# A change to a kernel

A Trainium2 kernel in Tile. Each change is traced through the code before it is run; then its result is given, and at the end why.

## The inputs

From the reference program:

~~~python
D_MODEL = 2048
BATCH = 1
SEQ = 256
DEPTH = 2
GRID_W = 64
CTX_LEN = 256
HEAD_DIM = 128
N_GROUPS = 4
GROUP_HEADS = D_MODEL // (N_GROUPS * HEAD_DIM)
GROUP_WIDTH = GROUP_HEADS * HEAD_DIM
MIX_WIDTH = N_GROUPS * GROUP_WIDTH
KV_HEADS = 2
KV_WIDTH = KV_HEADS * HEAD_DIM
DIFF_DIM = HEAD_DIM // 2
WINDOW = 128
Q_BLOCK = 128
NA_WIN_H = 8
NA_WIN_W = 16
NA_COL_BLOCK = 16
NA_KEY_COLS = NA_COL_BLOCK + NA_WIN_W
ROPE_THETA = 10000.0
EPS = 1e-6
NEG_INF = -1e30
IN_SIZES = (GROUP_WIDTH, GROUP_WIDTH, GROUP_WIDTH,
            GROUP_WIDTH, KV_WIDTH, KV_WIDTH,
            GROUP_WIDTH, GROUP_WIDTH, GROUP_WIDTH,
            GROUP_WIDTH, KV_WIDTH, KV_WIDTH,
            MIX_WIDTH)
IN_WIDTH = sum(IN_SIZES)
DEPTH_2 = 1
CHUNK = 64
N_META = 16
D_SSM = D_MODEL // 2
SSM_GROUP = 16
N_SSM_GROUPS = D_SSM // SSM_GROUP
SSM_STATE = 64
DT_MIN = 1e-3
DT_MAX = 1e-1
MLA_HEADS = 8
QK_NOPE = 128
QK_ROPE = 64
V_HEAD = 128
Q_LORA = 512
KV_LORA = 256
ROPE_BASE = 10000.0
def setup_inputs(seed=0):
    out = dict(first_inputs(seed))
    for name, value in second_inputs(seed + 1).items():
        if name != "x":
            out[name + "_2"] = value
    return out
def setup_inputs(seed=0):
    import zlib
    import numpy as np
    out = dict(_drawn_inputs(seed))
    spreads = {}
    factors = {'win_sink': 8.0,
     'qk_q_norm_g': 8.0,
     'qk_k_norm_g': 6.682,
     'lam_re_2': 162.552,
     'lam_im_2': 23.048,
     'log_dt_2': 21.616,
     'b_re_2': 8.0,
     'b_im_2': 8.0,
     'c_re_2': 8.0,
     'c_im_2': 8.0}
    for name, (base, spread) in spreads.items():
        noise = np.random.default_rng([zlib.crc32(name.encode()), seed]).standard_normal(out[name].shape)
        drawn = base * np.exp(spread * noise) if base else spread * noise
        out[name] = __import__('jax').numpy.asarray(drawn.astype(out[name].dtype))
    for name, factor in factors.items():
        out[name] = (out[name] * factor).astype(out[name].dtype)
    return out
~~~

## The kernel

This version passes the check below. Parts that the changes do not touch are left out, as marked.

~~~python
import math
from collections import deque
from contextlib import ExitStack
import numpy as np
import concourse.bass as bass
import concourse.tile as tile
from concourse import mybir
from concourse._compat import with_exitstack
F32 = mybir.dt.float32
F32R = mybir.dt.float32r
I32 = mybir.dt.int32
AF = mybir.ActivationFunctionType
ALU = mybir.AluOpType
AX = mybir.AxisListType
ADD, SUB, MUL, MAX = ALU.add, ALU.subtract, ALU.mult, ALU.max
# ... lines 16 to 19 left out
PITCH = 516
LAT, CTX = 2, 258
HD_SCALE = 128 ** -0.5
DIFF_SCALE = 64 ** -0.5
# ... lines 24 to 26 left out
def _win_blocks():
# ... lines 28 to 32 left out
    p = lambda key, b, i=0: (key, _r(b + 256 * i, b + 256 * i + 256))
# ... lines 34 to 46 left out
WIN = _win_blocks()
HEAD0 = {"A": 0, "B": 4, "N": 8, "D": 12}
G_M = {"A": 0, "B": 1, "N": 2, "D": 3}
def _pack(w, kk, cols):
# ... lines 51 to 53 left out
    for k0 in range(0, K, kk):
        u = t[k0:k0 + kk][:, :, cols].transpose(1, 0, 2)
        out.append(np.ascontiguousarray(u).reshape(-1))
# ... lines 57 to 70 left out
def _pack_parts(w, parts, cols):
# ... lines 72 to 74 left out
    for kk in parts:
        u = t[k0:k0 + kk][:, :, cols].transpose(1, 0, 2)
        out.append(np.ascontiguousarray(u).reshape(-1))
        k0 += kk
    return out
def _layout2(i):
# ... lines 81 to 113 left out
    for nm, key in (("mixg", "mix_norm_2"), ("qag", "q_a_norm_2"), ("kvg", "kv_a_norm_2"), ("ong", "out_norm_ssm_2"),
                    ("oag", "out_norm_attn_2"), ("ffng", "ffn_norm_2"), ("dsk", "d_skip_2"), ("bglu", "b_glu_2"), ("convb", "conv_b_2")):
        g[nm] = _cols(i[key][0])
# ... lines 117 to 124 left out
    for v, key in enumerate(("c_re_2", "c_im_2")):
        c = i[key][0]
# ... lines 127 to 167 left out
def _layout(i):
# ... lines 169 to 172 left out
    for l in range(2):
        units = []
        for key, cols in WIN:
# ... lines 176 to 181 left out
    g["postg"] = _cols(i["post_norm_g"])
# ... lines 183 to 196 left out
def program(ctx: ExitStack, tc: tile.TileContext, A, stop=None):
    nc = tc.nc
    V, S, P, T, SY = nc.vector, nc.scalar, nc.gpsimd, nc.tensor, nc.sync
    ctx.enter_context(tc.manual_schedule())
    const = ctx.enter_context(tc.tile_pool(name="const", bufs=1))
    wp = ctx.enter_context(tc.tile_pool(name="wp", bufs=2))
# ... lines 203 to 205 left out
    def cst(name, shape, src=None, eng=None):
        t = const.tile(list(shape), F32, name=name)
        if src is not None:
            (eng or S).dma_start(out=t, in_=A[src])
# ... lines 210 to 213 left out
    class Stream:
        RB, HB = 5, 5
        def __init__(self):
            self.seq, self.raw, self.hl = [], {}, {}
            self.loaded = self.high_n = self.low_n = self.used = 0
        def add(self, key, name, u0, n, size=512):
            for u in range(n):
                self.seq.append((key, name, u0 * 65536 + u * 128 * size, size))
        def add_sizes(self, key, name, off, sizes):
            for z in sizes:
                self.seq.append((key, name, off, z))
                off += 128 * z
            return off
        def load_to(self, n):
            while self.loaded < min(n, len(self.seq)):
                j = self.loaded
                _, name, off, size = self.seq[j]
                t = wp.tile([128, 512], F32, tag="raw", name="raw", bufs=self.RB)
                SY.dma_start(out=t[:, :size], in_=A[name][off:off + 128 * size].rearrange("(p f) -> p f", p=128))
                self.raw[j] = t
                self.loaded += 1
        def high_to(self, n):
            while self.high_n < min(n, len(self.seq)):
                j = self.high_n
                self.load_to(j + 1)
                size = self.seq[j][3]
                h = wp.tile([128, 512], F32R, tag="wh", name="wh", bufs=self.HB)
                S.copy(out=h[:, :size], in_=self.raw[j][:, :size])
                self.hl[j] = h
                self.high_n += 1
        def low_to(self, n):
            self.high_to(n)
            while self.low_n < min(n, len(self.seq)):
                j = self.low_n
                size = self.seq[j][3]
                r, h = self.raw.pop(j), self.hl[j]
                lo = wp.tile([128, 512], F32R, tag="wl", name="wl", bufs=self.HB)
                V.tensor_sub(lo[:, :size], r[:, :size], h[:, :size].bitcast(F32))
                self.hl[j] = (h, lo)
                self.low_n += 1
        def take(self, key, n, width):
            self.low_to(self.used + n)
            self.high_to(self.used + self.HB)
            out = []
            for _ in range(n):
                j = self.used
                assert self.seq[j][0] == key, (self.seq[j], key)
                size = self.seq[j][3]
                self.used += 1
                h, lo = self.hl.pop(j)
                for k in range(size // width):
                    out.append((h[:, k * width:(k + 1) * width], lo[:, k * width:(k + 1) * width]))
            return out
        def ahead(self, n):
            self.low_to(self.used - n + self.HB)
            self.load_to(self.low_n + self.RB)
# ... lines 270 to 275 left out
    W = Stream()
    class Pipe:
        def __init__(self):
            self.wait, self.act, self.go = deque(), [], True
        def add(self, g):
            self.wait.append(g)
# ... lines 282 to 289 left out
        def pre(self):
            for g in list(self.act):
                self._run(g)
        def post(self):
            for g in list(self.act):
                self._run(g)
            while self.wait and self.go:
                g = self.wait.popleft()
                self.act.append(g)
                self.go = False
                self._run(g)
        def busy(self):
            return bool(self.wait or self.act)
    pipe, vp = Pipe(), Pipe()
    pend = []
    def evacs():
        while pend:
            pend.pop(0)()
    def pre():
        pipe.pre()
        vp.pre()
    def post():
        pipe.post()
        vp.post()
    def idle():
        evacs()
        pre()
        post()
    def drain(*pipes):
        evacs()
        while any(p.busy() for p in pipes):
            idle()
    lock = {"X": False}
    def hold(name="X"):
        while lock[name]:
            yield
            yield
        lock[name] = True
    def mm3(out, wh, wl, ah, al, start, stop):
        T.matmul(out, wh, ah, start=start, stop=False)
        T.matmul(out, wh, al, start=False, stop=False)
        T.matmul(out, wl, ah, start=False, stop=stop)
    def split(h, lo, src):
        S.copy(out=h, in_=src)
        V.tensor_tensor(out=lo, in0=src, in1=h.bitcast(F32), op=SUB)
    def gsplit(h, lo, src, g):
        S.activation(out=h, in_=src, func=AF.Copy, scale=g)
        V.scalar_tensor_tensor(out=lo, in0=src, scalar=g, in1=h.bitcast(F32), op0=MUL, op1=SUB)
    def pair(key, nk, act_, ranges, evac, before=None):
# ... lines 339 to 341 left out
        while k0 < nk:
            nu = min(2, (nk - k0 + 1) // 2)
            evacs()
            if before:
                before(k0)
            w = W.take(key, nu, 256)
            pre()
            W.ahead(nu)
            products(ps, w, act_, ranges, k0, nk, lambda t, k: t[:, k, :])
            k0 += len(w)
            post()
        pend.append(lambda: evac(ps))
# ... lines 354 to 364 left out
    postg = cst("postg", [128, 2, 16], "postg")
# ... lines 366 to 368 left out
    mod = [const.tile([128, 2, 48], F32, name=f"mod{l}") for l in range(2)]
    gsc = const.tile([128, 2, 16], F32, name="gsc")
    gpo = const.tile([128, 2, 16], F32, name="gpo")
# ... lines 372 to 377 left out
    hb = const.tile([128, 16, PITCH], F32, name="hb")
    sm = ctx.enter_context(tc.tile_pool(name="sm", bufs=6))
    def small(name, n, bufs=6):
# ... lines 381 to 383 left out
    def rstd_of(pst, n, dim, name, bufs=2):
# ... lines 385 to 387 left out
        P.tensor_tensor(out=r, in0=v, in1=mhalf[:, :n], op=ALU.pow)
        return r
    def rstd_row(tag, acc, n, dim, out, first=0):
        tiles, t = [], 0
        while t < n:
            w = min(128, n - t) if t or not first else first
            tiles.append((t, w))
            t += w
        pst = ps_(tag)
        for i, (t, w) in enumerate(tiles):
            colsum(pst, i, acc[:, t:t + w], w)
        yield
        v, r = small("rv", 4, 1), small("rr", 4, 1)
        for w in sorted({w for _, w in tiles}):
# ... lines 402 to 404 left out
            P.tensor_tensor(out=r[:w, c], in0=v[:w, c], in1=mhalf[:w, c], op=ALU.pow)
# ... lines 406 to 410 left out
        S.copy(out=out, in_=psb[:, :n])
    def run_now(g):
        for _ in g:
# ... lines 414 to 418 left out
    aw = b1.enter_context(tc.tile_pool(name="aw", bufs=2))
    nH = act.tile([128, 16, 512], F32R, name="nH")
    nL = act.tile([128, 16, 512], F32R, name="nL")
    N_ = (nH, nL)
    rope = act.tile([128, 4, 256], F32, name="rope")
    S.dma_start(out=rope, in_=A["rope"])
    win = act.tile([128, 2, 128], F32, name="win")
    S.dma_start(out=win, in_=A["win"])
    nam = act.tile([128, 256], F32, name="nam")
    S.dma_start(out=nam, in_=A["na"])
    def t2k(name="t2"):
        return aw.tile([128, 512], F32, tag="t2", name=name, bufs=3)
    def p2k(name="P"):
        return aw.tile([128, 512], F32, tag="P", name=name, bufs=3)
    FULL, LATC, CTXC = (0, 512), (0, 256), (256, 512)
    DUO = 0, 4
    for l in range(2):
        if l == 1:
            for i in range(3):
                W.add((1, "c") + WIN[i][0], "win1", 8 * i, 8)
        if l == 0:
            for j in range(4):
                for i in DUO:
                    W.add((0,) + WIN[i][0], "win0", 8 * i + 2 * j, 2)
        for i, (key, _) in enumerate(WIN):
            if l or i not in DUO:
                W.add((l,) + key, f"win{l}", 8 * i, 8)
        for m in range(8 if l else 5):
            W.add((l, "o", m), f"wout{l}", 8 * m, 8)
        if l == 0:
            for c in "cl":
                for m in range(5, 8):
                    W.add((0, "o" + c, m), "wout0", 8 * m, 8)
    for p in (0, 1, 4, 5, 6, 7, 2, 3):
        W.add(("in2", p), "win2", 8 * p, 4 if p == 7 else 8)
    for p in range(6):
        W.add(("qb", p), "wqb", 2 * p, 2)
    for p in range(4):
        W.add(("kvb", p), "wkvb", 2 * p, 2)
    for p in range(8):
        W.add(("ob", p), "wob", 4 * p, 4)
    for p in range(4):
        W.add(("glu", p), "wglu", 4 * p, 4)
    for p in range(8):
        W.add(("oa", p), "woa", 4 * p, 4)
    for part, (a, b) in enumerate(((0, FA), (FA, 43))):
        for m in range(a, b):
            W.add(("up", m), "wup", 8 * m, 8)
        off = 0
        for p in range(8):
            off = W.add_sizes(("dn", part, p), ("wda", "wdb")[part], off, [256 * z for z in _kparts(b - a)])
    cs = const.tile([128, 16, 2], F32, name="cs")
    th = t2k("th")[:, :32]
    cT = p2k("cT")[:, :32].rearrange("p (k v) -> p k v", v=2)
    SY.dma_start(out=cT, in_=A["cT"])
    thv = th.rearrange("p (k v) -> p k v", v=2)
    S.activation(out=thv, in_=cT, func=AF.Tanh, scale=0.5)
    V.scalar_tensor_tensor(out=cs, in0=thv, scalar=1.0, in1=cT, op0=ADD, op1=MUL)
    V.tensor_scalar(cs, cs, 0.5, None, op0=MUL)
    def mod_acc(acc, v, k, w, first):
        if first:
            V.tensor_scalar(acc, w, cs[:, k, v:v + 1], None, op0=MUL)
        else:
            V.scalar_tensor_tensor(out=acc, in0=w, scalar=cs[:, k, v:v + 1], in1=acc, op0=MUL, op1=ADD)
# ... lines 483 to 485 left out
    def slots():
        while True:
            for tag, n in (("kk", 2), ("kk", 2), ("qq", 2), ("qq", 2), ("vh", 4), ("vl", 4)) + (("kp", 1), ("kp", 1), ("acc0", 1), ("acc1", 1), ("mraw", 1), ("mraw", 1)):
# ... lines 489 to 491 left out
    slot = slots()
    def mod_load(q):
        out = [next(slot) for _ in range(16)]
        k = 0
        while k < 16:
            t, j = out[k]
            n = 1
            while k + n < 16 and n < 4 and out[k + n][0] is t:
                n += 1
            SY.dma_start(out=t[:, j:j + n, :], in_=mod_src(0, q, k, n))
            k += n
        return [t[:, j, :] for t, j in out]
    fins = []
    def mod_first(q, steps):
        raw = mod_load(q)
# ... lines 507 to 513 stand in the diff
                    S.activation(out=acc[v], in_=raw[0], func=AF.Copy, scale=cs[:, 0, v:v + 1])
            elif k in on_pe:
                T.matmul(ps[:2, :], cs[:, k, :], raw[k], start=(k == on_pe[0]), stop=False)
            else:
                for v in range(2):
                    mod_acc(acc[v], v, k, raw[k], False)
            if k == 2 and fins:
                fins.pop(0)()
            elif k > 2:
                next(steps, None)
        for v in range(2):
            T.matmul(ps[:2, :], sel[:, v, :], acc[v], start=False, stop=(v == 1))
        row = aw.tile([2, 512], F32, tag="sqa", name="row", bufs=1)
        S.copy(out=row, in_=ps[:2, :])
        def finish():
# ... lines 529 to 531 left out
            V.tensor_tensor(out=mod[0][:, :, 4 * q:4 * q + 4].rearrange("p v j -> p j v"),
# ... lines 533 to 536 left out
        fins.append(finish)
    def mod_later(l, q, vs):
# ... lines 539 to 544 left out
        acc = {v: aw.tile([128, 512], F32, tag=f"acc{v}", name="acc", bufs=1) for v in vs}
        for k in range(16):
            w = raws.pop(k)
            for v in vs:
                mod_acc(acc[v], v, k, w, k == 0)
# ... lines 550 to 554 left out
                    yield
                    yield
                    yield from hold()
                else:
                    yield
        pt = ps_("X")
        for v in vs:
            for j in range(4):
                T.matmul(pt[:, 4 * v + j:4 * v + j + 1], acc[v][:, j * 128:(j + 1) * 128], ones[:, 0:1], start=True, stop=True)
        yield "go"
        for v in vs:
            V.tensor_tensor(out=mod[l][:, v, 4 * q:4 * q + 4], in0=pt[:, 4 * v:4 * v + 4], in1=bmod[:, l, 4 * q:4 * q + 4], op=ADD)
        lock["X"] = False
    def gains(l, k0, k1, vs=slice(0, 2)):
        V.scalar_tensor_tensor(out=gsc[:, vs, k0:k1], in0=mod[l][:, vs, 16 + k0:16 + k1], scalar=1.0,
                               in1=preg[:, l, k0:k1].unsqueeze(1).to_broadcast([128, vs.stop - vs.start, k1 - k0]), op0=ADD, op1=MUL)
    def norm_in(k):
        t = t2k("nrm")
        for v, c in enumerate((LATC, CTXC)):
            S.activation(out=t[:, c[0]:c[1]], in_=hb[:, k, 2 + c[0]:2 + c[1]], func=AF.Identity,
                         scale=gsc[:, v, k:k + 1], bias=mod[0][:, v, k:k + 1])
        split(nH[:, k, :], nL[:, k, :], t)
# ... lines 577 to 594 stand in the diff
    mod_first(0, none)
    for k in range(4):
        SY.dma_start(out=hb[:, 4 * k:4 * k + 4, 2:514], in_=A["xc"][:, 4 * k:4 * k + 4, :])
    W.load_to(4)
    xacc, xacc2 = p2k("xacc"), p2k("xacc2")
    for k in range(16):
        xs = hb[:, k, 2:514]
        if k < 2:
            S.activation(out=(xacc, xacc2)[k], in_=xs, func=AF.Square)
        else:
            sq = t2k("sq")
            S.activation(out=sq, in_=xs, func=AF.Square)
            if k % 3 == 1:
                P.tensor_tensor(out=xacc2, in0=xacc2, in1=sq, op=ADD)
            else:
                V.tensor_tensor(out=xacc, in0=xacc, in1=sq, op=ADD)
    V.tensor_tensor(out=xacc, in0=xacc, in1=xacc2, op=ADD)
    rb = p2k("rb")
    run_now(rstd_row("O", xacc, 512, D, rb))
    for k in range(16):
        P.tensor_tensor(out=hb[:, k, 2:514], in0=hb[:, k, 2:514], in1=rb, op=MUL)
    for j in range(3):
        steps = first_steps(j)
        mod_first(5 + j, steps)
        mod_first(1 + j, steps)
        run_now(steps)
        W.load_to(4 * j + 8)
    fins.pop(0)()
    run_now(first_steps(3))
    def dump_split(h, lo, dst):
        o = t2k("dbg")
        V.tensor_tensor(out=o[:, :h.shape[1]], in0=h.bitcast(F32), in1=lo.bitcast(F32), op=ADD)
        SY.dma_start(out=dst, in_=o[:, :h.shape[1]])
    if stop == "n0":
# ... lines 629 to 633 left out
    lamt, pr = p2k("lamt"), p2k("lamp")
    lamt = lamt.rearrange("p (l i d) -> p l i d", l=2, i=4)
    pr = pr[:, :256].rearrange("p (l i d) -> p l i d", l=2, i=2)
    S.dma_start(out=lamt, in_=A["lam"])
    V.tensor_tensor(out=pr, in0=lamt[:, :, 0::2, :], in1=lamt[:, :, 1::2, :], op=MUL)
    sm4 = small("lam4", 4, 1)
    sm4v = sm4.rearrange("p (l i) -> p l i", i=2)
    V.tensor_reduce(out=sm4v, in_=pr, axis=AX.X, op=ADD)
    S.activation(out=sm4, in_=sm4, func=AF.Exp)
    for l in range(2):
        li = 0.8 - 0.6 * math.exp(-0.3 * l)
        V.tensor_tensor(out=lamc[:, l, 0:1], in0=sm4v[:, l, 1:2], in1=sm4v[:, l, 0:1], op=SUB)
# ... lines 646 to 648 left out
        V.tensor_scalar(q, x, first, None, op0=MUL)
# ... lines 650 to 652 left out
    def s5_tables():
# ... lines 654 to 686 left out
        V.tensor_tensor(out=x, in0=re, in1=dt, op=MUL)
        V.tensor_tensor(out=th_, in0=im, in1=dt, op=MUL)
# ... lines 689 to 693 left out
        V.tensor_scalar(k, k, MAGIC, None, op0=SUB)
        V.scalar_tensor_tensor(out=a, in0=k, scalar=-6.28125, in1=th_, op0=MUL, op1=ADD)
        V.scalar_tensor_tensor(out=a, in0=k, scalar=-2029 / 1048576, in1=a, op0=MUL, op1=ADD)
        V.scalar_tensor_tensor(out=a, in0=k, scalar=-(2 * math.pi - 6.28125 - 2029 / 1048576), in1=a, op0=MUL, op1=ADD)
        yield
        yield
        V.tensor_scalar(a, a, 0.5, None, op0=MUL)
        V.tensor_tensor(out=x2, in0=a, in1=a, op=MUL)
        f_ = math.factorial
        horner(q, x2, [-1 / f_(11), 1 / f_(9), -1 / f_(7), 1 / f_(5), -1 / f_(3)], 1 / f_(13))
        V.scalar_tensor_tensor(out=sn, in0=q, scalar=1.0, in1=a, op0=ADD, op1=MUL)
# ... lines 705 to 707 left out
        V.tensor_scalar(c1, q, 1.0, None, op0=ADD)
        co0, si0 = pw[:, 0, 0, :], pw[:, 0, 1, :]
        V.scalar_tensor_tensor(out=com, in0=sn, scalar=-2.0, in1=sn, op0=MUL, op1=MUL)
        V.tensor_scalar(co0, com, 1.0, None, op0=ADD)
        V.scalar_tensor_tensor(out=si0, in0=sn, scalar=2.0, in1=c1, op0=MUL, op1=MUL)
# ... lines 713 to 715 left out
        V.tensor_tensor(out=nre, in0=em, in1=co0, op=MUL)
        V.tensor_tensor(out=nre, in0=nre, in1=com, op=ADD)
        V.tensor_tensor(out=nim, in0=s5r, in1=si0, op=MUL)
        V.tensor_tensor(out=inv, in0=re, in1=re, op=MUL)
        V.tensor_tensor(out=u, in0=im, in1=im, op=MUL)
        V.tensor_tensor(out=inv, in0=inv, in1=u, op=ADD)
# ... lines 722 to 731 left out
        for i in range(2):
# ... lines 733 to 739 left out
            for v, op in enumerate((SUB, ADD)):
# ... lines 741 to 745 left out
                for g_ in range(2):
                    S.activation(out=o[:, :, g_, :], in_=tab[:, 0], func=AF.Copy, scale=half[:, g_:g_ + 1])
                P.dma_start(out=btab[v, :, n0:n0 + 16, :].rearrange("p n c -> p (n c)"), in_=o.rearrange("p n g c -> p (n g c)"))
# ... lines 749 to 761 left out
        for n in range(32):
# ... lines 763 to 782 left out
            for lev in range(5, 9):
                if lev < 8:
                    yield
                    yield
                    tab = t2k("eb").rearrange("p (v t) -> p v t", v=2)
                L = 1 << lev
                w = min(L, NT - L)
                c, s_ = pw[:, lev, 0, n:n + 1], pw[:, lev, 1, n:n + 1]
                er, ei = e[:, 0, L:L + w], e[:, 1, L:L + w]
                ta, tb = tab[:, 0, :w], tab[:, 1, :w]
                V.tensor_scalar(ta, e[:, 1, :w], s_, None, op0=MUL)
                V.tensor_scalar(tb, e[:, 1, :w], c, None, op0=MUL)
                V.scalar_tensor_tensor(out=er, in0=e[:, 0, :w], scalar=c, in1=ta, op0=MUL, op1=SUB)
                V.scalar_tensor_tensor(out=ei, in0=e[:, 0, :w], scalar=s_, in1=tb, op0=MUL, op1=ADD)
            P.dma_start(out=etab[n], in_=e)
    have, done_o = {}, {}
    left = {"S": 0, "PV": 0, "kp": 0}
    def O_at(l, m, a, b):
        base = LAT if l == 0 else CTX
        return hb[:, m, base + a:base + b]
    def finish_o(l, m, n, src):
        o = O_at(l, m, 0, n)
        if have.get((l, m)):
            V.scalar_tensor_tensor(out=o, in0=src[:, :n], scalar=0.5, in1=o, op0=MUL, op1=MUL)
        else:
            S.activation(out=o, in_=src[:, :n], func=AF.Copy, scale=0.5)
            have[l, m] = "o"
        done_o[l, m] = done_o.get((l, m), 0) + 1
    def evac_gate(l, m0, pss, n):
        o = [O_at(l, m0 + i, 0, n) for i in range(2)]
        t = [t2k("gt")[:, :n] for i in range(2)]
        for i in range(2):
            S.activation(out=t[i], in_=pss[i][:, :n], func=AF.Tanh, scale=0.5)
        for i in range(2):
            got = have.get((l, m0 + i))
            V.scalar_tensor_tensor(out=t[i] if got else o[i], in0=t[i], scalar=1.0, in1=pss[i][:, :n], op0=ADD, op1=MUL)
            if got:
                P.tensor_tensor(out=o[i], in0=t[i], in1=o[i], op=MUL)
# ... lines 821 to 827 left out
    def roped(srcs, which, dsts):
        ts = [aw.tile([128, 256], F32, tag="qr", name="qr", bufs=2) for _ in srcs]
# ... lines 830 to 833 left out
        for t in ts:
            P.tensor_tensor(out=t, in0=t, in1=rope[:, 2 * which + 1, :], op=MUL)
# ... lines 836 to 843 left out
    def kept(n, pss):
        while left["kp"]:
            idle()
        left["kp"] = len(pss)
        out = []
        for ps in pss:
            t = aw.tile([128, 512], F32, tag="kp", name="kp", bufs=2)
            S.copy(out=t[:, :n], in_=ps[:, :n])
            out.append(t[:, :n])
        return out
    def evac_qk(l, what, grp, i, ps2, c0, n, new=True):
        if new:
            while left["S"]:
                idle()
            qk[what] = tuple(aw.tile([128, 2, 512], F32R, tag=what * 2, name="qk" + what, bufs=2) for _ in range(2))
# ... lines 859 to 872 left out
        if what == "q":
            for j in range(2):
# ... lines 875 to 877 left out
                left["S"] += 1
                left["PV"] += 1
# ... lines 880 to 882 left out
        S.activation(out=t[:, :n], in_=src, func=AF.Square)
        return t
    def dnorm(l, what, i, raw, n, h, lo):
# ... lines 886 to 889 left out
        for m in range(2):
            sq = sqa(raw[m], n)
# ... lines 892 to 900 left out
        for m in range(2):
            if what == "k":
# ... lines 903 to 906 left out
                V.scalar_tensor_tensor(out=raw[m], in0=psb[:, :n], scalar=g, in1=raw[m], op0=MUL, op1=MUL)
            else:
                rq_of[2 * i + m] = rs[:, nt * m:nt * m + nt]
                S.activation(out=raw[m], in_=raw[m], func=AF.Copy, scale=g)
        turned = [t[:, :256] for t in raw]
        roped(turned, 0, turned)
        split2([h[:, m, :n] for m in range(2)], [lo[:, m, :n] for m in range(2)], raw)
        lock["X"] = False
        left["kp"] = 0
    vv = {}
    def evac_v(i, ps2, c0, n, new=True):
        if new and i == 0:
            while left["PV"]:
                idle()
            vv["v"] = tuple(aw.tile([128, 4, 512], F32R, tag=t, name=t, bufs=1) for t in ("vh", "vl"))
        pipe.add(vtr(i, kept(n, ps2), c0, n))
    def vtr(i, raw, c0, n):
        h, lo = vv["v"]
        yield from hold()
        for m in range(2):
            a = 2 * i + m
            pt = ps_("X")
            for j in range(0, n, 128):
                T.transpose(pt[:, j:j + 128], raw[m][:, j:j + 128], ident)
# ... lines 931 to 935 left out
        left["kp"] = 0
    def s_max(ps, scale, scol=None, m=None, sinkc=None):
# ... lines 938 to 943 left out
        elif sinkc is not None:
            V.tensor_scalar(nm, m, scale, sinkc, op0=MUL, op1=MAX)
            V.tensor_scalar(nm, nm, -1.0, None, op0=MUL)
        else:
            V.tensor_scalar(nm, m, -scale, None, op0=MUL)
        return nm
    def s_exp(ps, scale, out, nm, scol=None, sinkc=None):
        s = small("s", 1, 8)
        S.activation(out=out, in_=ps, func=AF.Exp, bias=nm, scale=scale if scol is None else scol, accum_out=s)
# ... lines 953 to 955 left out
        S.activation(out=e, in_=sinkc, func=AF.Exp, bias=nm, scale=1.0)
# ... lines 957 to 963 left out
    def head(l, grp, hh, qi, kh, vb, with_ctx):
# ... lines 965 to 967 left out
        scale = DIFF_SCALE if grp == "A" else HD_SCALE
# ... lines 969 to 974 left out
        def lat_scores(qt):
            if grp == "N" and qt == 0:
                t = p2k("nab").rearrange("p (a b) -> p a b", a=2)
                SY.dma_start(out=t, in_=A["nab"][l, hh])
                nb.append(t)
            out = []
            for s_ in range(subs):
                ps = ps_("S")
                scores(ps, s_, qt * 128, 0, 512)
                out.append(ps)
            return out
        def ctx_scores():
            out = [ps_("S") for _ in range(subs)]
# ... lines 988 to 991 left out
        def soft(pss, qts, n):
            if nb and len(nb) == 1:
                V.scalar_tensor_tensor(out=nb[0], in0=nb[0], scalar=1.0 / HD_SCALE,
                                       in1=nam.unsqueeze(1).to_broadcast([128, 2, 256]), op0=MUL, op1=ADD)
                nb.append(True)
            out, nms, sums = [None] * subs, {}, {}
            for i in reversed(range(subs)):
                out[i] = p2k()
                for c, qt in enumerate(qts):
# ... lines 1001 to 1003 left out
                    if n == 512 and grp == "N":
                        ma, mb, mx = small("ma", 1), small("mb", 1), small("m", 1)
                        V.tensor_reduce(out=mb, in_=p[:, 256:], axis=AX.X, op=MAX)
                        V.tensor_tensor_reduce(out=p[:, :256], in0=p[:, :256], in1=nb[0][:, qt, :], scale=1.0, scalar=-3.0e38,
# ... lines 1008 to 1012 left out
                    nms[i, c] = s_max(p, scale, scol, mx, sk)
            for i in reversed(range(subs)):
                for c, qt in enumerate(qts):
                    scol = rq_of[hh][:, qt:qt + 1] if grp == "D" else None
                    sums[i, c] = s_exp(pss[i][:, c * n:c * n + n], scale, out[i][:, c * n:c * n + n], nms[i, c], scol, sk)
            return out, sums, n, len(qts)
        def norm(x):
            out, sums, n, cnt = x
            for c in range(cnt):
                o = [t[:, c * n:c * n + n] for t in out]
                rs = [s_inv(*sums[i, c]) for i in range(subs)]
                if grp == "A":
                    r2 = small("r2", 1)
                    V.tensor_tensor(out=r2, in0=rs[1], in1=lamc[:, l, 0:1], op=MUL)
                    S.activation(out=o[1], in_=o[1], func=AF.Copy, scale=r2)
                    V.scalar_tensor_tensor(out=o[0], in0=o[0], scalar=rs[0], in1=o[1], op0=MUL, op1=ADD)
                else:
                    S.activation(out=o[0], in_=o[0], func=AF.Copy, scale=rs[0])
# ... lines 1031 to 1052 left out
        if not with_ctx:
            left["S"] -= 1
# ... lines 1055 to 1059 left out
        if with_ctx:
            sc = ctx_scores()
            left["S"] -= 1
# ... lines 1063 to 1089 left out
        left["PV"] -= 1
# ... lines 1091 to 1098 left out
        else:
            S.activation(out=o, in_=po[:, :n], func=AF.Copy, scale=lamc[:, l, 1:2])
# ... lines 1101 to 1112 left out
        V.tensor_tensor(out=o, in0=psb[:, :n], in1=o, op=MUL)
        done_o[l, m] = done_o.get((l, m), 0) + 1
        lock["X"] = False
    def in_evac(l, key, rg, new=True):
        n = rg[1] - rg[0]
        if key[0] == "v":
            return lambda ps: evac_v(key[2], ps, rg[0], n, new)
        if key[0] == "g":
            return lambda ps: evac_gate(l, 2 * key[1], ps, n)
        return lambda ps: evac_qk(l, key[0], key[1], key[2], ps, rg[0], n, new)
    def layer_in(l, before=None):
        for i, key in sorted(((i, key) for i, (key, _) in enumerate(WIN)), key=lambda x: (l or x[0] not in DUO, x[0])):
            if l == 0 and i in DUO:
                pend.append(lambda ps=duo_ps[DUO.index(i)], f=in_evac(0, key, FULL): f(ps))
                continue
            rg = FULL if l == 0 or key[0] in "kv" else LATC
# ... lines 1129 to 1131 left out
            pair((l,) + key, KC, N_, (rg, rg), in_evac(l, key, rg, new), None if i else before)
    accs, acc_of = (lambda: p2k("zacc"), lambda: acc272[:, 16:]), [None]
    def out_pair(l, key, m2, rg, before=None):
        def f(ps):
            n = rg[1] - rg[0]
            acc = accs[l]() if m2 == 0 else acc_of[0]
            acc_of[0] = acc
            for m in range(2):
                k = 2 * m2 + m
                S.copy(out=O_at(l, k, rg[0], rg[1]), in_=ps[m][:, :n])
                if k == 0:
                    S.activation(out=acc, in_=ps[m][:, :n], func=AF.Square)
                else:
                    sq = t2k("sq")
                    S.activation(out=sq[:, :n], in_=ps[m][:, :n], func=AF.Square)
                    a = acc if acc.shape[1] == n else acc[:, rg[0]:rg[1]]
                    P.tensor_tensor(out=a, in0=a, in1=sq[:, :n], op=ADD)
        pair(key, KC, N_, (rg, rg), f, before)
    def y_split(l, n):
        def f(k0):
            ks = range(k0, k0 + 4)
            while any(done_o.get((l, k)) != 2 for k in ks):
                idle()
            split2([nH[:, k, :n] for k in ks], [nL[:, k, :n] for k in ks], [O_at(l, k, 0, n) for k in ks])
        return f
    def trans(v, zacc, done):
# ... lines 1158 to 1164 left out
        def scaled(j):
            for k in range(4 * j, 4 * j + 4):
                z = O_at(0, k, c0, c0 + 256)
                (V if k % 2 else P).tensor_tensor(out=z, in0=z, in1=rb[:, :256], op=MUL)
        load(0)
        load(1)
        rb = p2k("rb")
        hacc = rb[:, 256:]
        yield from rstd_row("O", zacc[:, sl], 256, D, rb[:, :256])
# ... lines 1174 to 1176 left out
        for j in range(4):
            if j < 3:
                scaled(j + 1)
            for k in range(4 * j, 4 * j + 4):
                z = O_at(0, k, c0, c0 + 256)
                V.scalar_tensor_tensor(out=z, in0=z, scalar=gpo[:, v, k:k + 1], in1=xs[j][:, k - 4 * j, :], op0=MUL, op1=ADD)
                if k == 0:
                    S.activation(out=hacc, in_=z, func=AF.Square)
                else:
                    sq = t2k("sq")
                    S.activation(out=sq[:, :256], in_=z, func=AF.Square)
                    P.tensor_tensor(out=hacc, in0=hacc, in1=sq[:, :256], op=ADD)
# ... lines 1189 to 1192 left out
        for _ in range(3 if v else 0):
            yield
        yield from rstd_row("O", hacc, 256, D, rb[:, :256])
        done[v] = rb
    def normed(v, done):
        c0 = 256 * v
        def f(k0):
# ... lines 1200 to 1203 left out
            shift = [mod[1][:, v, k:k + 1] for k in ks]
# ... lines 1205 to 1212 left out
    for q in range(8, 12):
        vp.add(mod_later(0, q, (0, 1)))
    for q in range(8):
        vp.add(mod_later(1, q, (0, 1)))
    for q in range(8, 12):
        vp.add(mod_later(1, q, (0,)))
    layer_in(0)
    if stop == "att0":
        drain(pipe, vp)
        SY.dma_start(out=A["dbg"], in_=hb[:, :, 2:514])
        b1.close()
        return
    for m in range(5):
        out_pair(0, (0, "o", m), m, FULL, y_split(0, 512) if m == 0 else None)
    for m in range(5, 8):
        out_pair(0, (0, "oc", m), m, CTXC)
    drain(vp)
    gains(1, 0, 16)
    for v in range(2):
        V.tensor_tensor(out=gpo[:, v, :], in0=mod[0][:, v, 32:48], in1=postg[:, 0, :], op=MUL)
    done = {}
    zacc = acc_of[0]
    pipe.add(trans(1, zacc, done))
    for m in range(5, 8):
        out_pair(0, (0, "ol", m), m, LATC)
    evacs()
    while 1 not in done:
        idle()
    pipe.add(trans(0, zacc, done))
    for i in range(3):
        key = WIN[i][0]
        pair((1, "c") + key, KC, N_, (CTXC, CTXC), in_evac(1, key, CTXC), None if i else normed(1, done))
    while 0 not in done:
        idle()
    if stop == "l0":
        drain(pipe)
        SY.dma_start(out=A["dbg"], in_=hb[:, :, 2:514])
        b1.close()
        return
    vp.add(s5_tables())
    V.tensor_tensor(out=gpo[:, 0, :], in0=mod[1][:, 0, 32:48], in1=postg[:, 1, :], op=MUL)
    layer_in(1, normed(0, done))
    for m in range(8):
        out_pair(1, (1, "o", m), m, LATC, y_split(1, 256) if m == 0 else None)
    drain(pipe, vp)
    b1.close()
    zp = ctx.enter_context(tc.tile_pool(name="zp", bufs=1))
    b2 = ExitStack()
    psp = b2.enter_context(tc.tile_pool(name="ps2", bufs=1, space=bass.MemoryType.PSUM))
    m2 = b2.enter_context(tc.tile_pool(name="m2", bufs=1))
    mw = b2.enter_context(tc.tile_pool(name="mw", bufs=2))
    PSB.update(mm=2, bu0=1, bu1=1, y=1, S=1, PT=1, O=1)
    lock["PT"] = False
    def mt_(name, shape, dt=F32, src=None):
        t = m2.tile(list(shape), dt, name=name)
        if src:
            SY.dma_start(out=t, in_=A[src])
        return t
# ... lines 1271 to 1300 left out
    uF = lambda j: hb[:, j, NQ:2 * NQ]
    gF = lambda j: hb[:, 8 + j, NQ:2 * NQ]
    h2 = lambda k: hb[:, k, 0:NQ]
    both = {"on": False, "i": 0}
    def pair2(key, nk, act_, ranges, evac, before=None, tags=None):
# ... lines 1306 to 1312 left out
        while k0 < nk:
            nu = min(2, (nk - k0 + 1) // 2)
            evacs()
            if before:
                before(k0)
            w = W.take(key, nu, 256)
            pre()
            W.ahead(nu)
# ... lines 1321 to 1324 left out
            post()
        pend.append(lambda: evac(ps))
    def rms_row(acc, n, dim, tag, done):
        out = ring("row", NT, 3)[:, :n]
        yield from rstd_row(tag, acc, n, dim, out)
        done(out)
    def rms_cols(acc, tiles, dim, name, tag, done):
        pst = ps_(tag)
        n = len(tiles)
        for i, (a, b) in enumerate(tiles):
            colsum(pst, i, acc[:, a:b], b - a)
        yield
        r, v = small(name, n, 1), small(name + "v", n, 1)
        for i, (a, b) in enumerate(tiles):
            V.tensor_scalar(v[:b - a, i:i + 1], pst[:b - a, i:i + 1], 1.0 / dim, EPS, op0=MUL, op1=ADD)
            P.tensor_tensor(out=r[:b - a, i:i + 1], in0=v[:b - a, i:i + 1], in1=mhalf[:b - a, 0:1], op=ALU.pow)
        done(r)
    def add_sq(acc, src, first, n, scale=1.0):
        if first:
            S.activation(out=acc, in_=src, func=AF.Square, scale=scale)
        else:
            sq = tw("sq")
            S.activation(out=sq[:, :n], in_=src, func=AF.Square, scale=scale)
            P.tensor_tensor(out=acc, in0=acc, in1=sq[:, :n], op=ADD)
# ... lines 1349 to 1354 left out
    def meta_in():
        S.copy(out=hb[:, :, 0:2], in_=meta[:, :, 14:16])
        msq = mw.tile([128, 16, 16], F32, tag="e", name="msq", bufs=2)
        S.activation(out=msq, in_=meta, func=AF.Square)
        V.tensor_reduce(out=acc272[:, 0:16], in_=msq.rearrange("p k t -> p t k"), axis=AX.X, op=ADD)
        V.tensor_tensor(out=meta, in0=meta, in1=mixg.unsqueeze(2).to_broadcast([128, 16, 16]), op=MUL)
        x2v = [t.rearrange("p (k t) -> p k t", t=NT) for t in (XH, XL)]
        split(x2v[0][:, :, 0:16], x2v[1][:, :, 0:16], meta)
    def tokens(k0):
        ks = range(k0, k0 + 4)
        ts = [tw("zr")[:, :256] for _ in ks]
        hs = [hb[:, k, LAT:LAT + 256] for k in ks]
        for i, k in enumerate(ks):
            (P if i in (2,3) else V).tensor_tensor(out=ts[i], in0=hb[:, k, CTX:CTX + 256], in1=R["z"], op=MUL)
        for i, k in enumerate(ks):
            V.scalar_tensor_tensor(out=hs[i], in0=ts[i], scalar=gpo[:, 0, k:k + 1], in1=hs[i], op0=MUL, op1=ADD)
# ... lines 1371 to 1376 left out
    def s5():
# ... lines 1378 to 1389 left out
        def rotate(n, bu, e):
# ... lines 1391 to 1403 left out
            for i, (x, w, x_, w_, op) in enumerate(((a2, co, a4, si, ADD), (a4, co, a2, si, SUB))):
                o, o_ = ring(f"pr{i}", NT, 3), ring("pr", NT, 1)
                P.tensor_tensor(out=o, in0=x, in1=w, op=MUL)
                P.tensor_tensor(out=o_, in0=x_, in1=w_, op=MUL)
                P.tensor_tensor(out=o, in0=o, in1=o_, op=op)
                out.append(o)
            return out
        todo = deque()
        def gelu(j, yps):
            y, w = ring("gy", NQ, 1), ring("gw", NQ, 1)
            def a():
                V.scalar_tensor_tensor(out=y, in0=uF(j), scalar=dsk[:, j:j + 1], in1=yps[:, 14:NT], op0=MUL, op1=ADD)
                S.activation(out=w, in_=y, func=AF.Square, scale=math.sqrt(0.044715))
            def b():
                V.scalar_tensor_tensor(out=w, in0=w, scalar=1.0, in1=y, op0=ADD, op1=MUL)
                S.activation(out=w, in_=w, func=AF.Tanh, scale=math.sqrt(2 / math.pi))
            def c():
                V.scalar_tensor_tensor(out=w, in0=w, scalar=1.0, in1=y, op0=ADD, op1=MUL)
                S.activation(out=gF(j), in_=w, func=AF.Copy, scale=0.5)
                S.activation(out=uu[0][j][:, :NQ], in_=w, func=AF.Copy, scale=0.5)
# ... lines 1424 to 1439 left out
        for n in range(35):
# ... lines 1441 to 1461 left out
            if n < 32:
                late.append((n, c, rotate(n, bu, e)))
# ... lines 1464 to 1471 left out
        while late or todo:
# ... lines 1473 to 1480 left out
    def both_split(hs, los, srcs, gs=None):
        for i in range(len(srcs)):
            if gs is None:
                S.copy(out=hs[i], in_=srcs[i])
            else:
                S.activation(out=hs[i], in_=srcs[i], func=AF.Copy, scale=gs[i])
# ... lines 1487 to 1491 left out
    def times_row(ps, a, b, row, name):
        ts = [tw(name)[:, :b - a] for _ in ps]
# ... lines 1494 to 1511 left out
    accq, acckv = ring("acc", NT, 2)[:, :NQ], ring("acc", NT, 2)
# ... lines 1513 to 1529 left out
    def rope_to(hs, los, ts, tab, kept):
        w = ts[0].shape[1]
        rs = [tw("r")[:, :w] for _ in ts]
# ... lines 1533 to 1536 left out
        for r in rs:
            P.tensor_tensor(out=r, in0=r, in1=rope2[:, 1, tab:tab + w], op=MUL)
# ... lines 1539 to 1545 left out
    def kpe():
        ps = ps_("mm")
        for k0 in (0, 8):
            evacs()
            w = W.take(("in2", 7), 2, 128)
            pre()
            W.ahead(2)
# ... lines 1553 to 1555 left out
            post()
        pend.append(lambda: ev_kpe(ps))
    def in2(p, evac, **kw):
        pair2(("in2", p), KC, x2, (all_, all_), evac, **kw)
    in2(0, ev_u0, before=tokens)
    in2(1, ev_u(1), tags=("bu0", "bu1"))
    vp.add(s5())
# ... lines 1563 to 1582 left out
    ACC2 = ring("acc", NT, 2)[:, :NQ]
    MS = 192 ** -0.5
    headsS, headsPV = [0], [0]
    def mla_head(h, j, kk, vv2):
# ... lines 1587 to 1595 left out
        def soft(o, qt):
            m = small("m", 1)
            V.tensor_tensor_reduce(out=o, in0=o, in1=mask2[:, qt, :], scale=1.0, scalar=-3.0e38, op0=ADD, op1=MAX, accum_out=m)
            nm = s_max(None, MS, m=m)
            t = ring("P", NT, 2)
            s_, _ = s_exp(o, MS, t, nm)
            return t, s_
        def norm(t, s_):
            S.activation(out=t, in_=t, func=AF.Copy, scale=s_inv(s_, None))
# ... lines 1605 to 1649 left out
    def kv_pair(p):
        evacs()
        while headsS[0] < 2 * (p - 1) or headsPV[0] < 2 * (p - 1):
            idle()
        w = W.take(("kvb", p), 2, 512)
        pre()
        W.ahead(2)
# ... lines 1657 to 1670 left out
        post()
        def evac():
            S.activation(out=v0[:, 256 * p:256 * p + 256], in_=pv[0][:16, :256], func=AF.Copy, scale=R["kc"][:16, 0:1])
# ... lines 1674 to 1677 left out
        pend.append(evac)
# ... lines 1679 to 1681 left out
    drain(pipe)
    pace["s5"] = 99
    nq2 = ((0, NQ), (0, NQ))
    acca = ring("acc", NT, 2)[:, :NQ]
# ... lines 1686 to 1695 left out
    V.tensor_reduce(out=mm_[:2], in_=ps3, axis=AX.X, op=MAX)
    V.tensor_tensor(out=pm, in0=ps3, in1=mm_[:2].unsqueeze(2).to_broadcast([2, 8, 16]), op=SUB)
    S.activation(out=pm, in_=pm, func=AF.Exp, scale=MS)
    V.tensor_reduce(out=mm_[:2], in_=pm, axis=AX.X, op=ADD)
    V.reciprocal(mm_[:2], mm_[:2])
    V.tensor_tensor(out=pm, in0=pm, in1=mm_[:2].unsqueeze(2).to_broadcast([2, 8, 16]), op=MUL)
# ... lines 1702 to 1705 left out
    S.copy(out=pmT, in_=pt[:16, :16])
# ... lines 1707 to 1710 left out
    S.copy(out=ym, in_=po[:, :16].rearrange("p (h t) -> p h t", t=2))
    V.tensor_tensor(out=ysq, in0=ym, in1=ym, op=MUL)
    V.tensor_reduce(out=ACC2[:, 0:2], in_=ysq.rearrange("p h t -> p t h"), axis=AX.X, op=ADD)
    V.tensor_tensor(out=ym, in0=ym, in1=oag.unsqueeze(2).to_broadcast([128, 8, 2]), op=MUL)
# ... lines 1715 to 1718 left out
    def ev_ob(p):
        def f(ps):
            while "b" not in R:
                idle()
            t = times_row(ps, 0, NQ, R["b"], "ob")
            for m in range(2):
                (P if m else V).tensor_tensor(out=h2(2 * p + m), in0=h2(2 * p + m), in1=t[m], op=ADD)
        return f
    def ev_glu(p):
        def f(ps):
            j = slice(2 * p, 2 * p + 2)
            t = [tw("gl")[:, :NQ] for m in range(2)]
            for m in range(2):
                S.activation(out=t[m], in_=ps[m][:, :NQ], func=AF.Tanh, scale=0.5, bias=bglu[:, 2 * p + m:2 * p + m + 1])
# ... lines 1733 to 1737 left out
            if p == 3:
                vp.add(rms_row(acca, NQ, 1024, "y", keep("a")))
        return f
    def ev_oa(p):
        def f(ps):
            while "a" not in R:
                idle()
            ks = range(2 * p, 2 * p + 2)
            t = times_row(ps, 0, NQ, R["a"], "oa")
            for m, k in enumerate(ks):
                (P if m else V).tensor_tensor(out=h2(k), in0=h2(k), in1=t[m], op=ADD)
# ... lines 1749 to 1754 left out
    drain(vp)
    V.tensor_scalar(bglu, bglu, 0.5, None, op0=MUL)
    V.tensor_scalar(ong, ong, 0.5, None, op0=MUL)
# ... lines 1758 to 1761 left out
    drain(pipe, vp)
    b2.close()
    if stop == "h2":
        SY.dma_start(out=A["dbg"][:, :, :NQ], in_=hb[:, :, :NQ])
# ... lines 1766 to 1768 left out
    m2 = b3.enter_context(tc.tile_pool(name="m3", bufs=1))
# ... lines 1770 to 1778 left out
    def ev_up(m, i):
        def f(ps):
# ... lines 1781 to 1783 left out
            S.activation(out=a, in_=t[:, 2:], func=AF.Identity, scale=convw[:, 2, m:m + 1], bias=convb[:, m:m + 1])
# ... lines 1785 to 1789 left out
            P.tensor_tensor(out=v, in0=v, in1=a, op=MUL)
            split(yy[0][i], yy[1][i], v)
        return f
    def ev_dn(p, last):
        def f(ps):
            for m in range(2):
                k = 2 * p + m
                hk = hb[:, k, 2:NQ]
# ... lines 1798 to 1806 left out
    evacs()
    run_now(rms_row(accf, 256, D, "PT", keep("f")))
    for k in range(16):
        o = mw.tile([128, 256], F32, tag="out", name="out", bufs=4)
        V.scalar_tensor_tensor(out=o, in0=hb[:, k, 2:NQ], scalar=fing[:, k:k + 1], in1=R["f"], op0=MUL, op1=MUL)
# ... lines 1812 to 1828 left out
~~~

## The check

Each version is built for the chip and then run in the instruction-level simulator with its race detector on. The run must end, and the outputs must be finite and agree with the reference within bounds. A version can fail by a data race, a semaphore race, a deadlock, NaN or inf, wrong values, a read of memory that it has not written, or a refusal by the build. The simulator fills memory that was never written with NaN and refuses most reads of bytes that still belong to an earlier tile. Tile gives a tile its slot at its first write; tiles of one tag take their slots in the order in which the code first writes them, while other ready work may be reordered; a deadlock over slots is found when the kernel is built. The race detector takes semaphore waits and drains, with what follows from them, as order. Queue order serves between TensorE's matmuls and transposes, except in the row-tile case below; on another engine it does not order a compute instruction's write after an earlier compute instruction's read, whatever the distance. It also counts as data races, when nothing orders them, two engines on one PSUM bank and 32-partition quadrant, reads included; two matmuls from different row tiles of one tiling mode into one bank and quadrant; and two Pool instructions in which different Q7 cores both read or both write the same 16 partitions, the cores being counted from each operand's start partition. A wait on an engine's compute instruction covers its earlier compute instructions. Most reads of SBUF or PSUM bytes last written under another tensor's name are refused, padding included.

## Change 1, to the kernel above

~~~diff
--- before.py
+++ after.py
@@ -507,11 +507,16 @@
         ps = ps_("S")
         acc = aw.tile([128, 2, 512], F32, tag=("pth", "ptl")[q // 4], name="acc", bufs=1)
         acc = [acc[:, v, :] for v in range(2)]
-        on_pe = [k for k in range(16) if k % 2 or k in ()]
+        on_pe = [k for k in range(16) if k % 2 and k > 1]
         for k in range(16):
             if k == 0:
                 for v in range(2):
                     S.activation(out=acc[v], in_=raw[0], func=AF.Copy, scale=cs[:, 0, v:v + 1])
+            elif k == 1:
+                for v in range(2):
+                    t = p2k("mp")
+                    S.activation(out=t, in_=raw[1], func=AF.Copy, scale=cs[:, 1, v:v + 1])
+                    P.tensor_tensor(out=acc[v], in0=acc[v], in1=t, op=ADD)
             elif k in on_pe:
                 T.matmul(ps[:2, :], cs[:, k, :], raw[k], start=(k == on_pe[0]), stop=False)
             else:
@@ -577,18 +582,18 @@
     duo_ps = [[ps_(t) for t in tags] for tags in (("mm", "mm"), ("mm", "PT"))]
     def first_steps(j):
         ws = []
+        for i in DUO:
+            ws.append(W.take((0,) + WIN[i][0], 2, 256))
+            yield
         for k in range(4):
             norm_in(4 * j + k)
             yield
-        for i in DUO:
-            ws.append(W.take((0,) + WIN[i][0], 2, 256))
+        for _ in range(6):
             yield
         for i in range(4):
             for ps, w in zip(duo_ps, ws):
                 products(ps, w[i:i + 1], N_, (FULL, FULL), 4 * j + i, KC, lambda t, k: t[:, k, :])
-                yield
-                yield
-                if False:
+                for _ in range(1):
                     yield
     none = iter(())
     mod_first(4, none)
~~~

### Trace

1. The hunks, in order.
- Hunk 1a: `on_pe` in `mod_first` loses k = 1. It was 1,3,...,15 and becomes 3,5,...,15. PSUM tile `ps` of tag "S" is touched.
- Hunk 1b: a new branch for k = 1. Two tiles `p2k("mp")` (tag "P", 3 bufs, [128,512] fp32) are written by ScalarE from `raw[1]` and added by GpSimd into `acc[v]` (tag "pth" or "ptl").
- Hunk 2a: `first_steps` moves the two `W.take` calls ahead of the four `norm_in` calls (tags "raw", "wh", "wl", 5 bufs each).
- Hunk 2b: six empty yields are added, and each product is followed by one yield in place of two.

2. PSUM group in `mod_first`. Is the first matmul still a start? `start=(k == on_pe[0])` is evaluated with `on_pe[0]` = 3. At k = 1 the new `elif k == 1` catches the trip, at k = 2 `mod_acc` runs on VectorE, and at k = 3 the matmul has start=True. k = 5 to 15 follow with start=False. Then `T.matmul(ps[:2, :], sel[:, v, :], acc[v], start=False, stop=(v == 1))` adds the two sums. `sel` is set in an omitted line and unchanged. Nothing writes `ps` before k = 3, so the bits are cleared first and seven products and the two selections accumulate. Closed.

3. Arithmetic of k = 1. Is a term lost or doubled? Term 0 goes to `acc[v]` by activation. Term 1 is `raw[1] * cs[:, 1, v]` in `t`, then `acc[v] + t`. Even terms 2 to 14 go through `mod_acc(..., False)`. Odd terms 3 to 15 go on PE. All 16 terms appear once for each v. Both forms are fp32, so only rounding moves. Closed by `P.tensor_tensor(out=acc[v], in0=acc[v], in1=t, op=ADD)`.

4. Legality and order of the new instructions. ScalarE reads SBUF `raw[1]` with a [128,1] scale, the same form as k = 0. GpSimd reads and writes SBUF only, with no PSUM operand. ScalarE writes `acc[v]`, GpSimd rewrites it, and VectorE rewrites it at k = 2. These are tracked tile accesses on three engines, so each gets a semaphore. The in-place add works element on element. Both adds start at partition 0 and cover 128 partitions, so each Q7 core keeps its own 16 partitions. Neither add reads what the other wrote. Closed.

5. Slots of tag "P". Could `mp` wait on a tile that is never released? Before `mod_first(4, none)` the printed user of the tag is `cT`, last read by `V.scalar_tensor_tensor(out=cs, ...)`. `mod_first(4)` and `mod_first(0)` write four `mp` tiles, each read once by GpSimd at once. Then `xacc`, `xacc2` and `rb` take the three slots. Their last readers, the `hb` multiplications by `rb` among them, are issued before `mod_first(5, steps)`. The j loop adds four `mp` tiles a trip. `lamt` and `lamp` come later. No holder outlives its place, and the tag keeps its size. Closed.

6. The generator's counts. Each `mod_first` calls `next(steps, None)` for k = 3 to 15, 13 times, so 26 for both calls. The old generator yields 4+2+16 = 22 times, the new one 2+4+6+8 = 20. `run_now(steps)` ends whatever is left. With new nexts 1 and 2 the takes run, 3 to 6 the norms, 7 to 12 nothing, and 13 issues product (i=0, first pair). All products are issued within the second call.

7. Is `mod[0]` or `gsc` ready at the moved norms? `fins` holds f4 after the first call. `mod_first(0)` runs f4, and `mod_first(5)` runs f0 at k = 2. The norms of j = 0 now begin at k = 5 of `mod_first(5)`, later than before (k = 3), so the writers still stand ahead in the code. For j = 1, f5 and f1 have run by k = 2 of `mod_first(6)`. For j = 3 the line `fins.pop(0)()` runs f3. Closed.

8. Keys and indices of the takes. The sequence for layer 0 is two units for each DUO member, for j = 0 to 3. The take order inside one j is unchanged, so the assertion on the key holds. Each take returns 4 pieces of width 256, and `w[i:i+1]` serves i = 0..3 with k = 4j+i. Values match.

9. Slots of "wh", j = 0. Take 0 has used = 0: `low_to(2)`, then `high_to(5)` fills all five "wh" slots with units 0 to 4. Take 1 has used = 2: `low_to(4)`, then `high_to(7)`, so units 5 and 6 need slots. Units 0 to 3 are held until their products. Unit 4 waits for j = 1. So the ScalarE copy into unit 5 must follow product (i=1), which needs `nH[:, 0, :]` and `nH[:, 1, :]`, written by ScalarE in `norm_in`. Does this close a cycle?

10. By data and slots alone: unit 5 copy -> products i = 0,1 -> `nH`, `nL` of k = 0,1 -> `hb`, `gsc`, "t2" slots. None of the latter needs units 5 or 6, for the products of j = 0 use units 0 to 3 only. The graph has no cycle. In the code order of ScalarE, however, the copies of 5 and 6 now stand before the norms, where earlier they stood after them. A strictly code-ordered ScalarE queue would block at unit 5 for ever. The stated behaviour is that only first writes of one tag keep code order, while other ready work may be reordered. `norm_in` writes tag "t2" and the standing tiles `nH` and `nL`, so it may pass the blocked copy. What `tc.manual_schedule()` does to that freedom is not printed. This stays the open risk.

11. Does the earlier version already lean on such passing? There the copy of unit 6 stood before `S.copy(out=row, ...)` of `mod_first(5)`. By old next 13 the products for i = 0,1 of both pairs had been issued, freeing units 0 and 2, two slots from the free pool. So that version fits a strict order too and does not settle the question.

12. j = 1: used = 4, `high_to(9)` writes units 7 and 8 after units 1 and 3 were released by j = 0. Take 1 goes to 11 and again needs two slots from j = 1's products, as in step 9. j = 3 reaches 19 in the same way. "wl" holds at most four live units and "raw" tiles are freed by `V.tensor_sub`. Both close.

13. Weighing. Arithmetic, the PSUM group, engine legality, tag "P" and the readiness of `gsc` all close. The riskiest new access is the ScalarE copy into "wh" unit 5 ahead of `norm_in`. It is closed by the acyclic graph of step 10 if ready work of other tags may overtake. If the manual schedule pins each engine to code order, the build would meet a slot deadlock. The stated scheduling rule favours a pass, with deadlock as the one serious alternative.

Verdict before the run: it passes the check (chance of passing: 62 in 100).

### Result

The version deadlocked.

~~~text
DeadlockException: Deadlock detected!
Tile wh_394 (needed by I-395, InstTensorCopy from kernel.py::241) is waiting for a slot of tag 'wh' (without tag= or offset=, a tile's tag is its name) of pool 'wp' (bufs=5); all of that tag's slots are held by wh_370, wh_372, wh_378, wh_380, wh_384.
Tile mraw_451 (needed by I-459, InstDMACopy from kernel.py::501) is waiting for a slot of tag 'kp' of pool 'aw' (bufs=2); all of that tag's slots are held by mraw_332, mraw_450.
If the tiles on a line above must be live at the same time, raise bufs= for their tag or give some of them another tag.
  line 1829, in kernel: with _tile.TileContext(nc) as tc:
~~~

## Trying a fix

Step 10 found it: `wh_394`, the copy at I-395 line 241, is unit 5, and the five holders, `wh_370` to `wh_384`, are units 0 to 4. ScalarE keeps code order, so the norms behind it never run. These early takes need a shorter lookahead, not another place.

~~~diff
--- before.py
+++ after.py
@@ -252,7 +252,7 @@
                 self.hl[j] = (h, lo)
                 self.low_n += 1
-        def take(self, key, n, width):
+        def take(self, key, n, width, look=HB):
             self.low_to(self.used + n)
-            self.high_to(self.used + self.HB)
+            self.high_to(self.used + look)
             out = []
             for _ in range(n):
@@ -584,5 +584,5 @@
         ws = []
         for i in DUO:
-            ws.append(W.take((0,) + WIN[i][0], 2, 256))
+            ws.append(W.take((0,) + WIN[i][0], 2, 256, 2))
             yield
         for k in range(4):
~~~

The takes of j = 0 now copy only units 0 to 3. Those of j = 1 copy 4 to 7, which need three slots that the products of j = 0, already issued, give back; later trips repeat this. No ScalarE copy then waits for a product that stands later in the code. At most four "raw" tiles stay preloaded, and `pair` keeps its lookahead. The remaining risk is a second slot cycle behind the `mraw_451` line, which looks like a consequence of the stalled ScalarE. Chance of passing: 85 in 100.

The patched version passed the check.

The run confirms that the shorter lookahead closes the slot cycle at build time and that no second fault lay behind the `mraw_451` line; the patched version was not run on a chip. It cures the fault and keeps every hunk of change 1. It gives up only the early high copies of later units in `first_steps` and the loads that `high_to` issued for them, while other callers keep `HB`. No other printed place needs mending.

## Why change 1 failed

Under `ctx.enter_context(tc.manual_schedule())` ScalarE's work keeps its code order, as the deadlock bears out, so a slot request on ScalarE that finds no free slot must not stand ahead of ScalarE work that the release depends on. Before the change the norms preceded the takes, so the products could run and free slots while ScalarE waited.

On a chip. The build stops while the instructions are being ordered, so no program exists and nothing reaches a chip.

The trace in hindsight. Step 10 went wrong. It wrote that "A strictly code-ordered ScalarE queue would block at unit 5 for ever", then let `norm_in` pass the blocked copy on the ground that "other ready work may be reordered", and step 13 ranked deadlock second. That freedom was assumed although the kernel prints `ctx.enter_context(tc.manual_schedule())`, and the code's placing of `yield` and `next(steps, None)` is worked out by hand.

Step 10's "The graph has no cycle" is said of data and slots alone and leaves out the edges of ScalarE's order, so step 13 could not close the access by it.

Step 11 noted that the earlier version fits a strict order, and drew from it only that the question stays open. That fact was the contrast to use: the old order survives strict queues and the new one does not.

Step 12 passed over its own result: at j = 1 the second take calls `high_to(11)` and needs unit 9's slot from products whose norms stand later, so the same block would recur there (not run). In the patched version that take stops at unit 7.

The counts of steps 8 and 9 hold, and so do the totals of step 6, but its last sentence does not follow from them: next 13 is the last one of the first call, so the first product is issued there and only the other seven in the second call. This has no part in the deadlock.

To carry over. When a change under `manual_schedule()` moves a slot request ahead of other work on the same engine, count the live slots at that point. If none is free and the release depends, directly or through another engine, on work now behind the request on that engine, treat it as a deadlock.
